# A change to a kernel

A Trainium2 kernel in Tile. Each change is traced through the code before it is run; then its result is given, and at the end why.

## The inputs

From the reference program:

~~~python
D_MODEL = 1024
BATCH = 1
SEQ = 512
DEPTH = 2
N_HEADS = 16
HEAD_DIM = D_MODEL // N_HEADS
D_FF = -(-8 * D_MODEL // (3 * 256)) * 256
N_A_LAYERS = DEPTH // 2
N_B_LAYERS = DEPTH - N_A_LAYERS
BLOCK = 128
ROPE_THETA = 10000.0
NORM_EPS = 1e-6
DILATED_BRANCHES = ((128, 1), (512, 4), (2048, 16))
N_A_LAYERS_2 = DEPTH // 2
N_B_LAYERS_2 = DEPTH - N_A_LAYERS_2
HG_HEADS = 8
HG_DIM = D_MODEL // HG_HEADS
HG_CHUNK = 32
SW_Q_HEADS = 16
SW_KV_HEADS = 4
SW_HEAD_DIM = D_MODEL // SW_Q_HEADS
SW_GROUP = SW_Q_HEADS // SW_KV_HEADS
SW_WINDOW = 128
REL_BUCKETS = 32
REL_MAX_DIST = 128
FFN_DIM = 2816
CONV_WIDTH = 3
ALPHA = (2.0 * DEPTH) ** 0.25
BETA = (8.0 * DEPTH) ** -0.25
LN_EPS = 1e-5
RMS_EPS = 1e-6
_drawn_inputs = setup_inputs
def setup_inputs(seed=0):
    out = dict(first_inputs(seed))
    for name, value in second_inputs(seed + 1).items():
        if name != "x":
            out[name + "_2"] = value
    return out
def setup_inputs(seed=0):
    import zlib
    import numpy as np
    out = dict(_drawn_inputs(seed))
    spreads = {}
    factors = {'norm_mix': 3.402,
     'norm_kv': 8.0,
     'norm_ffn': 3.038,
     'norm_final': 2.821,
     'hgrn_lb_logits_2': 4.947,
     'hgrn_gnorm_w_2': 29.438,
     'swa_sinks_2': 31.274,
     'rel_bias_2': 4.545,
     'ffn_conv_b_2': 8.0}
    for name, (base, spread) in spreads.items():
        noise = np.random.default_rng([zlib.crc32(name.encode()), seed]).standard_normal(out[name].shape)
        drawn = base * np.exp(spread * noise) if base else spread * noise
        out[name] = __import__('jax').numpy.asarray(drawn.astype(out[name].dtype))
    for name, factor in factors.items():
        out[name] = (out[name] * factor).astype(out[name].dtype)
    return out
~~~

## The kernel

This version passes the check below. Parts that the changes do not touch are left out, as marked.

~~~python
import math
import numpy as np
import concourse.bass as bass
from concourse import mybir
F32 = mybir.dt.float32
F32R = mybir.dt.float32r
I32 = mybir.dt.int32
U8 = mybir.dt.uint8
AF = mybir.ActivationFunctionType
ALU = mybir.AluOpType
PSUM = bass.MemoryType.PSUM
P = 128
# ... lines 13 to 23 left out
def plan():
    out = []
    def cols(w, m, ks=range(KT), gain=None):
        out.append((w, [(k, m) for k in ks], gain))
    def rows(w, c, gain=None):
        for k0 in (0, 4):
            out.append((w, [(k, cc) for k in range(k0, k0 + 4) for cc in (c, c + 1)], gain))
    def late_out(w):
        for m in range(8):
            cols(w, m, range(LATE))
        for m0 in range(0, 8, LATE_M):
            out.append((w, [(k, m) for m in range(m0, m0 + LATE_M) for k in range(LATE, KT)], None))
    def gated(wa, ca, wb, cb, wd):
        for f0, nf in CHUNKS:
            for f in range(f0, f0 + nf):
                cols(wa, ca + f)
                cols(wb, cb + f)
# ... lines 41 to 50 left out
    for s in range(4):
        for c in (0, 1):
            cols("kv", 2 * s + c, gain="norm_kv")
        for c in (0, 1):
            cols("q_b", 2 * s + c, gain="norm_mix1")
        rows("kv", 8 + 2 * s, gain="norm_kv")
# ... lines 57 to 89 left out
CONSTS = (("ident", 128), ("ntri", 128), ("causal", 128), ("cos", 512), ("sin", 512), ("lncount", 512),
          ("lvl", 7 * 64), ("hot", 384))
# ... lines 92 to 97 left out
def _shape_constants():
# ... lines 99 to 125 left out
    hot = np.zeros((33, 384))
    hot[np.where(ok, bucket, 0), np.arange(384)] = ok
    hot[32] = np.where(ok, 0.0, NEG)
    put("hot", hot)
    return c
def _lay_out(x, norm_mix, w_qkv_a, w_o_a, norm_kv, w_kv, w_q_b, w_o_b, norm_ffn, w_gate, w_up, w_down,
# ... lines 132 to 142 left out
    blocks = plan()
    w = np.zeros((len(blocks), P, 1024), np.float32)
    for i, (name, tiles, _) in enumerate(blocks):
        m = mats[name]
        for t, (k, c) in enumerate(tiles):
# ... lines 148 to 162 left out
    return {
        "xT": np.ascontiguousarray(x[0].T.reshape(KT, P, S).transpose(1, 0, 2)),
        "w": w, "vecs": v, "consts": _shape_constants(),
        "rel": np.ascontiguousarray(rel_bias_2), "sinks": np.ascontiguousarray(swa_sinks_2),
# ... lines 167 to 170 left out
    def next(self):
        self.i += 1
        return self.items[self.i % len(self.items)]
# ... lines 174 to 179 stand in the diff
        o, w = VOFF[name]
        return self.vecs[:, o:o + w] if j is None else self.vecs[:, o + j:o + j + 1]
    def load_const(self, tile, name, n=P):
        o, w = COFF[name]
        self.nc.gpsimd.dma_start(out=tile, in_=self.A["consts"][0:n, o:o + w])
    def w_dma(self, i):
        if i >= len(self.blocks):
            return
        nc, (name, tiles, gain) = self.nc, self.blocks[i]
        n = len(tiles) * P
        st = self.ring.tile([P, 1024], F32, name="wst", bufs=2)
        nc.sync.dma_start(out=st[:, 0:n], in_=self.A["w"][i, :, 0:n])
        if gain:
            k0 = tiles[0][0]
            nk = len(set(k for k, _ in tiles))
            g = self.vec(gain)[:, k0:k0 + nk]
            v = st[:, 0:n].rearrange("p (k c) -> p k c", k=nk)
            nc.gpsimd.tensor_tensor(out=v, in0=v, in1=g.unsqueeze(2).to_broadcast([P, nk, n // nk]), op=ALU.mult)
        self.staged[i] = st
    def w_split(self, i):
        if i >= len(self.blocks):
            return
        nc = self.nc
        n = len(self.blocks[i][1]) * P
        st = self.staged.pop(i)
        hi = self.ring.tile([P, 1024], F32R, name="whi", bufs=3)
        lo = self.ring.tile([P, 1024], F32R, name="wlo", bufs=3)
        nc.scalar.activation(out=hi[:, 0:n], in_=st[:, 0:n], func=AF.Copy)
# ... lines 208 to 213 stand in the diff
                self.n_dma += 1
            self.w_split(self.n_split)
            self.n_split += 1
# ... lines 217 to 223 stand in the diff
        self.w_ahead(i + ahead)
        return self.split.pop(i)
    def mm3(self, out, lh, ll, rh, rl, start):
        self.mm(out, lh, rh, start)
        self.mm(out, lh, rl, False)
        self.mm(out, ll, rh, False)
    def cols(self, name, ks, rhs, bank, evac, first=True):
        hi, lo = self.w_next(name)
        for t, k in enumerate(ks):
            c = slice(t * P, (t + 1) * P)
            self.mm3(bank, hi[:, c], lo[:, c], rhs[0][:, k, :], rhs[1][:, k, :], t == 0)
            if t % 4 == 3 and t + 1 < len(ks):
                yield
# ... lines 237 to 255 stand in the diff
            out = bank[:, 256 * (i % 2):256 * (i % 2) + 256]
            ts = slice(i * P, (i + 1) * P)
            for k in range(KT):
                hi, lo = wb[k // 4]
                c = slice((k % 4) * 256, (k % 4 + 1) * 256)
                xh, xl = lhs[0][:, k, ts], lhs[1][:, k, ts]
                self.mm(out, xh, hi[:, c], k == 0 and i % 2 == 0)
                self.mm(out, xl, hi[:, c], False)
                self.mm(out, xh, lo[:, c], False)
# ... lines 265 to 271 left out
    def late_b(self, name, rhs, banks, evac):
        nk = KT - LATE
        for m0 in range(0, 8, LATE_M):
            hi, lo = self.w_next(name)
            for j in range(LATE_M):
                bank = banks.next()
                for kk in range(nk):
                    t = nk * j + kk
                    c = slice(t * P, (t + 1) * P)
                    self.mm3(bank, hi[:, c], lo[:, c], rhs[0][:, LATE + kk, :], rhs[1][:, LATE + kk, :], kk == 0)
                evac(m0 + j, bank)
            yield
    def weave(self, lin, n_lin, side, n_side):
        done = 0
        for j in range(n_lin):
            next(lin, None)
            while done < n_side * (j + 1) // n_lin:
                next(side, None)
                done += 1
        run(lin)
# ... lines 292 to 304 stand in the diff
            nc.scalar.activation(out=self.acc, in_=src, func=AF.Square)
# ... lines 306 to 312 stand in the diff
    def rsqrt(self, y, v, t):
        ve = self.nc.vector
        ve.tensor_scalar(out=y.bitcast(I32), in0=v.bitcast(I32), scalar1=-0.5, scalar2=1597463007.0,
                         op0=ALU.mult, op1=ALU.add)
        for _ in range(3):
            ve.tensor_tensor(out=t, in0=y, in1=y, op=ALU.mult)
            ve.scalar_tensor_tensor(out=t, in0=t, scalar=-0.5, in1=v, op0=ALU.mult, op1=ALU.mult)
            ve.scalar_tensor_tensor(out=y, in0=t, scalar=1.5, in1=y, op0=ALU.add, op1=ALU.mult)
    def rms_stats(self):
        nc, bk, sm = self.nc, self.bank[7], self.small
        for i in range(4):
            self.mm(bk[:, 2 * i:2 * i + 2], self.acc[:, i * P:(i + 1) * P], self.ones[:, 0:2], i == 0)
        nc.vector.tensor_scalar(out=sm[:, 0:4], in0=bk[:, 0:8:2], scalar1=1.0 / 1024, scalar2=1e-6,
                                op0=ALU.mult, op1=ALU.add)
# ... lines 327 to 330 left out
    def rms_bcast(self):
        bk = self.bank[7]
        for i in range(4):
            self.mm(bk[:, i * P:(i + 1) * P], self.ones, self.dg[:, i, :], i == 0)
        self.nc.scalar.activation(out=self.r_bc, in_=bk, func=AF.Copy)
    def ln_part(self, m, bank, first):
        nc, x = self.nc, self.x[:, m, :]
        (self.add_alpha if first else self.add_res)(m, bank)
        if m == 0:
            self.mm(self.bank[7], self.mean_w, x, True)
        nc.vector.tensor_tensor(out=x, in0=x, in1=self.bank[7], op=ALU.subtract)
        if m == 0:
            nc.gpsimd.tensor_copy(out=self.acc1, in_=x)
        else:
            nc.gpsimd.tensor_tensor(out=self.acc1, in0=self.acc1, in1=x, op=ALU.add)
# ... lines 346 to 351 stand in the diff
            self.mm(bk[:, 4 * i + 2:4 * i + 4], self.acc[:, ts], self.ones[:, 0:2], False)
        nc.vector.tensor_scalar(out=sm, in0=bk[:, 0:16:2], scalar1=1.0 / 1024, scalar2=None, op0=ALU.mult)
        mu, ms, t, r = sm[:, 0:8:2], sm[:, 1:8:2], self.small2[:, 0:4], self.r_tok
        nc.vector.tensor_tensor(out=t, in0=mu, in1=mu, op=ALU.mult)
        nc.vector.scalar_tensor_tensor(out=ms, in0=ms, scalar=1e-5, in1=t, op0=ALU.add, op1=ALU.subtract)
        self.rsqrt(r, ms, t)
        nc.vector.tensor_tensor(out=mu, in0=mu, in1=r, op=ALU.mult)
        for i in range(4):
# ... lines 360 to 367 stand in the diff
        for i in range(4):
            self.mm(b2[:, i * P:(i + 1) * P], self.ones, self.dg2[:, i, :], i == 0)
        nc.scalar.activation(out=self.r_bc, in_=b2, func=AF.Copy)
        ts = {}
        def scale(m):
            t = ts[m] = self.tmp.tile([P, S], F32, name="sq", bufs=3)
            nc.vector.tensor_tensor(out=t, in0=self.x[:, m, :], in1=bk, op=ALU.mult)
            nc.gpsimd.tensor_tensor(out=t, in0=t, in1=self.r_bc, op=ALU.subtract)
        def affine(m):
            t = ts.pop(m)
            nc.scalar.activation(out=self.x[:, m, :], in_=t, func=AF.Identity, scale=self.vec(g, m), bias=self.vec(b, m))
            if split:
                nc.scalar.activation(out=self.xn[0][:, m, :], in_=t, func=AF.Identity, scale=self.vec(g, m),
                                     bias=self.vec(b, m))
                nc.vector.tensor_tensor(out=self.xn[1][:, m, :], in0=self.x[:, m, :],
                                        in1=self.xn[0][:, m, :].bitcast(F32), op=ALU.subtract)
            else:
                nc.sync.dma_start(out=self.out[:, m, :], in_=self.x[:, m, :])
        for m in range(KT + 2):
            if m < KT:
                scale(m)
            if m >= 2:
# ... lines 390 to 403 stand in the diff
        self.ident = f.tile([P, P], F32, name="ident")
        self.x = f.tile([P, KT, S], F32, name="x")
# ... lines 406 to 413 stand in the diff
        self.load_const(self.ident, "ident")
        self.ones = f.tile([P, P], F32, name="ones")
        nc.vector.memset(self.ones, 1.0)
# ... lines 417 to 420 left out
        self.acc = f.tile([P, S], F32, name="acc")
# ... lines 422 to 426 left out
    def setup2(self):
        nc, f = self.nc, self.fix
        self.lb = f.tile([P, 16], F32, name="lb")
        t = f.tile([P, 32], F32, name="lbt")
        l0, l1 = self.vec("lb0"), self.vec("lb1")
        nc.vector.tensor_tensor(out=t[:, 0:8], in0=l0, in1=l1, op=ALU.max)
        nc.vector.tensor_tensor(out=t[:, 8:16], in0=l0, in1=t[:, 0:8], op=ALU.subtract)
        nc.vector.tensor_tensor(out=t[:, 16:24], in0=l1, in1=t[:, 0:8], op=ALU.subtract)
        nc.scalar.activation(out=t[:, 8:24], in_=t[:, 8:24], func=AF.Exp)
        nc.vector.tensor_tensor(out=t[:, 24:32], in0=t[:, 8:16], in1=t[:, 16:24], op=ALU.add)
        nc.vector.reciprocal(out=t[:, 24:32], in_=t[:, 24:32])
        nc.vector.tensor_tensor(out=self.lb[:, 0:8], in0=t[:, 8:16], in1=t[:, 24:32], op=ALU.mult)
        nc.vector.tensor_scalar(out=self.lb[:, 8:16], in0=self.lb[:, 0:8], scalar1=-1.0, scalar2=1.0,
                                op0=ALU.mult, op1=ALU.add)
    def rel_setup(self):
        f = self.fix2
        self.acc1 = f.tile([P, S], F32, name="acc1")
        self.dg2 = f.tile([P, 4, P], F32, name="dg2")
        self.rel = f.tile([33, 16], F32, name="rel")
        self.hot = f.tile([33, 384], F32, name="hot")
        self.nc.vector.memset(self.rel, 1.0)
        self.nc.gpsimd.dma_start(out=self.rel[0:32, :], in_=self.A["rel"])
        self.load_const(self.hot, "hot", 33)
# ... lines 450 to 459 stand in the diff
    def stick(self):
        nc = self.nc
        lin, zr = Ring(self.bank[0:2]), Ring(self.bank[2:6])
        self.nc.scalar.preload_act_table_set("natural_log_exp_and_others")
        with self.tc.tile_pool(name="stick", bufs=1) as pool:
# ... lines 465 to 468 left out
            nc.vector.tensor_scalar(out=nones, in0=self.ones, scalar1=-1.0, scalar2=None, op0=ALU.mult)
# ... lines 470 to 475 left out
                def f(bank):
                    nc.vector.scalar_tensor_tensor(out=qkv[s][0][:, c, :], in0=bank, scalar=0.125, in1=self.r_bc,
                                                   op0=ALU.mult, op1=ALU.mult)
                return f
            def ev_k(s, c):
                def f(bank):
                    nc.vector.tensor_tensor(out=qkv[s][1][:, c, :], in0=bank, in1=self.r_bc, op=ALU.mult)
                return f
            def ev_v(s):
                def f(i, bank):
                    nc.scalar.activation(out=qkv[s][2][:, i, :], in_=bank, func=AF.Copy,
                                         scale=self.r_tok[:, i:i + 1])
# ... lines 488 to 509 left out
            def s1(p, u):
# ... lines 511 to 517 left out
                for n, (j, o0) in enumerate(UN[u]):
                    for h in (0, 1):
                        hs = slice(64 * h, 64 * h + 64)
                        self.mm(banks[h][:, o0:o0 + S - P * j], k[hs, c, P * j:P * j + P], q[hs, c, P * j:S], n == 0)
                for n, (j, o0) in enumerate(UN[u]):
                    for h in (0, 1):
                        self.mm(banks[h][:, o0:o0 + P], identr, causal, False)
                W, off = UW[u], UOFF[u]
                es = []
                for h in (0, 1):
                    e = pool.tile([P, S], F32, name="e", bufs=2)
                    nc.scalar.activation(out=e[:, 0:W], in_=banks[h][:, 0:W], func=AF.Abs)
                    nc.scalar.activation(out=e[:, 0:W], in_=e[:, 0:W], func=AF.Exp, scale=-1.0)
                    nc.scalar.activation(out=e[:, 0:W], in_=e[:, 0:W], func=AF.Ln, bias=1.0)
                    sp = pool.tile([P, S], F32, name="sp", bufs=2)
                    nc.vector.scalar_tensor_tensor(out=sp[:, 0:W], in0=banks[h][:, 0:W], scalar=0.0, in1=e[:, 0:W],
                                                   op0=ALU.max, op1=ALU.add)
                    hi, lo, _ = st[p][h]
                    nc.vector.tensor_copy(out=hi[:, off:off + W], in_=sp[:, 0:W])
                    nc.vector.tensor_tensor(out=lo[:, off:off + W], in0=sp[:, 0:W], in1=hi[:, off:off + W].bitcast(F32),
                                            op=ALU.subtract)
            def s2(p, u):
                banks = st.pop((p, u))
                W, off = UW[u], UOFF[u]
                for h in (0, 1):
                    for j, o0 in UN[u]:
                        for part in (0, 1):
                            sp = st[p][h][part]
                            n = S - P * j
                            self.mm(banks[h][:, o0:o0 + n], ntri, sp[:, JOFF[j]:JOFF[j] + n], False)
                            for jj in range(j + 1, 4):
                                n = S - P * jj
                                b0 = o0 + P * (jj - j)
                                self.mm(banks[h][:, b0:b0 + n], nones, sp[:, JOFF[jj]:JOFF[jj] + n], False)
                for h in (0, 1):
                    nc.scalar.activation(out=st[p][h][2][:, off:off + W], in_=banks[h][:, 0:W], func=AF.Exp)
            def s3(p):
                v = qkv[p // 2][2]
                ob = self.bank[6]
                for n, j in enumerate((0, 1, 2, 3)):
                    for h in (0, 1):
                        hv = (2 * (p % 2) + h) * 64
                        self.mm(ob[64 * h:64 * h + 64, P * j:S], v[:, j, hv:hv + 64],
                                st[p][h][2][:, JOFF[j]:JOFF[j] + S - P * j], n == 0)
                nc.scalar.activation(out=o[0][:, p, :], in_=ob, func=AF.Copy)
                nc.vector.tensor_tensor(out=o[1][:, p, :], in0=ob, in1=o[0][:, p, :].bitcast(F32), op=ALU.subtract)
# ... lines 564 to 586 left out
    def swiglu(self, l, gain_next):
        nc = self.nc
        lin = Ring(self.bank[0:6])
        with self.tc.tile_pool(name="ffn", bufs=1) as pool:
            h = (pool.tile([P, 8, S], F32R, name="hh"), pool.tile([P, 8, S], F32R, name="hl"))
            hold = {}
            def ev_g(bank):
                a = pool.tile([P, S], F32, name="a", bufs=2)
# ... lines 595 to 600 stand in the diff
                    nc.vector.tensor_tensor(out=b, in0=bank, in1=self.r_bc, op=ALU.mult)
                    nc.vector.tensor_tensor(out=b, in0=b, in1=hold["a"], op=ALU.mult)
                    self.split_act(h, i, b)
                return f
            for ci, (f0, nf) in enumerate(CHUNKS):
# ... lines 606 to 614 left out
                def ev(m):
                    def f(bank):
                        self.add_res(m, bank)
                        if ci == 2:
                            self.rms_prep(m, gain_next)
                    return f
                d = f"down{l}"
                run(self.cols_n((d, d), range(nf), h, (lin.next(), lin.next()), (ev(0), ev(1))))
                for m in range(2, 8):
                    run(self.cols(d, range(nf), h, lin.next(), ev(m)))
    def dilated(self):
        nc = self.nc
        lin, zr, tr = Ring(self.bank[0:2]), Ring(self.bank[2:4]), Ring(self.bank[4:6])
        with self.tc.tile_pool(name="dil", bufs=1) as pool:
            o = (pool.tile([P, KT, S], F32R, name="oh"), pool.tile([P, KT, S], F32R, name="ol"))
            cosr = pool.tile([P, S], F32, name="cosr")
# ... lines 631 to 640 left out
            def ev_rope(dst, c, scale):
                def f(bank):
                    d = dst[:, c, :]
                    t2 = pool.tile([P, S], F32, name="t2", bufs=2)
                    t3 = pool.tile([P, S], F32, name="t3", bufs=2)
                    nc.vector.scalar_tensor_tensor(out=t2, in0=bank, scalar=scale, in1=sinr, op0=ALU.mult, op1=ALU.mult)
                    for a in range(0, P, 32):
                        nc.sync.dma_start(out=t3[a:a + 32, :], in_=t2[a ^ 32:(a ^ 32) + 32, :])
                    nc.vector.scalar_tensor_tensor(out=d, in0=bank, scalar=scale, in1=cosr, op0=ALU.mult, op1=ALU.mult)
                    nc.gpsimd.tensor_tensor(out=d, in0=d, in1=t3, op=ALU.add)
                return f
            def ev_v(s):
                def f(i, bank):
                    nc.scalar.activation(out=qkv[s][2][:, i, :], in_=bank, func=AF.Copy,
                                         scale=self.r_tok[:, i:i + 1])
# ... lines 656 to 672 left out
            def d1(p, i):
# ... lines 674 to 678 left out
                for h in (0, 1):
                    hs = slice(64 * h, 64 * h + 64)
                    self.mm(banks[h][:, 0:W], q[hs, c, P * i:P * i + P], k[hs, c, 0:W], True)
                sm = pool.tile([P, 6], F32, name="sm", bufs=2)
                pr = [pool.tile([P, S], F32, name=f"pr{h}", bufs=LAG + 1) for h in (0, 1)]
                for h in (0, 1):
                    nc.vector.tensor_tensor_reduce(out=pr[h][:, 0:W], in0=banks[h][:, 0:W],
                                                   in1=lnc[:, 384 - P * i:S], scale=1.0, scalar=NEG,
                                                   op0=ALU.add, op1=ALU.max, accum_out=sm[:, h:h + 1])
# ... lines 688 to 696 left out
            def d2(p, i):
                pr = st.pop((p, i))
                for h in (0, 1):
                    bk = tr.next()
                    for j in range(i + 1):
                        nc.tensor.transpose(bk[:, P * j:P * j + P], pr[h][:, P * j:P * j + P], self.ident)
                    for j in range(i + 1):
                        c0 = WOFF[j] + P * (i - j)
                        dst, src = st[p][h][:, c0:c0 + P], bk[:, P * j:P * j + P]
                        if h:
                            nc.vector.tensor_copy(out=dst, in_=src)
                        else:
                            nc.scalar.activation(out=dst, in_=src, func=AF.Copy)
            def d3(p):
                v, ob = qkv[p // 2][2], self.bank[6]
                for j in range(4):
                    for h in (0, 1):
                        hv = (2 * (p % 2) + h) * 64
                        self.mm(ob[64 * h:64 * h + 64, P * j:S], v[:, j, hv:hv + 64],
                                st[p][h][:, WOFF[j]:WOFF[j] + S - P * j], j == 0)
                nc.scalar.activation(out=o[0][:, p, :], in_=ob, func=AF.Copy)
                nc.vector.tensor_tensor(out=o[1][:, p, :], in0=ob, in1=o[0][:, p, :].bitcast(F32), op=ALU.subtract)
# ... lines 719 to 739 left out
    def hgrn(self):
        nc = self.nc
        lin = Ring(self.bank[0:2])
        with self.tc.tile_pool(name="hgrn", bufs=1) as pool:
# ... lines 744 to 749 left out
            nc.vector.tensor_copy(out=lvl.rearrange("p a b -> p (a b)"), in_=t[:, 0:448])
            so = pool.tile([P, 8, P], F32, name="sd")
            nc.gpsimd.memset(so, 0.0)
            hd = {}
            def ev_q(g, c):
                def f(bank):
                    a = pool.tile([P, S], F32, name="a", bufs=2)
                    s_ = pool.tile([P, S], F32, name="s", bufs=1)
                    nc.vector.tensor_tensor(out=a, in0=bank, in1=self.r_bc, op=ALU.mult)
                    nc.scalar.activation(out=s_, in_=a, func=AF.Sigmoid)
                    nc.vector.tensor_tensor(out=hd[g]["q"][:, c, :], in0=a, in1=s_, op=ALU.mult)
                return f
            def ev_f(g, c):
                hh = 2 * g + c
                def f(bank):
                    a = pool.tile([P, S], F32, name="a", bufs=2)
                    s_ = pool.tile([P, S], F32, name="s", bufs=1)
                    nc.vector.tensor_tensor(out=a, in0=bank, in1=self.r_bc, op=ALU.mult)
                    nc.scalar.activation(out=s_, in_=a, func=AF.Sigmoid)
                    nc.vector.tensor_scalar(out=hd[g]["t"][:, c, :], in0=s_, scalar1=self.lb[:, 8 + hh:9 + hh],
                                            scalar2=self.lb[:, hh:hh + 1], op0=ALU.mult, op1=ALU.add)
                    nc.vector.tensor_scalar(out=hd[g]["k"][:, c, :], in0=hd[g]["t"][:, c, :], scalar1=-1.0, scalar2=1.0,
                                            op0=ALU.mult, op1=ALU.add)
                return f
            def ev_v(g):
                def f(i, bank):
                    nc.scalar.activation(out=hd[g]["v"][:, i, :], in_=bank, func=AF.Copy,
                                         scale=self.r_tok[:, i:i + 1])
                return f
            def ev_g(g, c):
                def f(bank):
                    a = pool.tile([P, S], F32, name="a", bufs=2)
                    s_ = pool.tile([P, S], F32, name="s", bufs=1)
                    nc.vector.tensor_tensor(out=a, in0=bank, in1=self.r_bc, op=ALU.mult)
                    nc.scalar.activation(out=s_, in_=a, func=AF.Sigmoid)
                    nc.vector.scalar_tensor_tensor(out=hd[g]["g"][:, c, :], in0=a, scalar=self.vec("gnorm"), in1=s_,
                                                   op0=ALU.mult, op1=ALU.mult)
# ... lines 787 to 810 left out
            def scan(g):
# ... lines 812 to 816 left out
                for h in (0, 1):
                    bk = ring.next()
                    for i in range(4):
                        ts = slice(P * i, P * i + P)
                        self.mm(bk[:, ts], k[:, h, ts], q[:, h, ts], i == 0)
                    nc.vector.copy_predicated(out=so[:, 4 * h:4 * h + 4, :], mask=eye.unsqueeze(1).to_broadcast([P, 4, P]),
                                              data=bk.rearrange("p (a b) -> p a b", a=4))
# ... lines 824 to 828 left out
                for l in range(9):
                    w = 1 << l
                    bk = ring.next()
                    if l < 7:
                        for h in (0, 1):
                            for i in range(4):
                                c0 = 256 * h + 64 * i
                                r = q[:, h, P * i:P * i + P].rearrange("p (b two w) -> p b two w", two=2, w=w)[:, :, 1, :]
                                self.mm(bk[:, c0:c0 + 64].rearrange("p (b w) -> p b w", w=w), k[:, h, P * i:P * i + P], r,
                                        h + i == 0)
                    elif l == 7:
                        for h in (0, 1):
                            for i in (0, 1):
                                c0 = 256 * h + P * i
                                self.mm(bk[:, c0:c0 + P], k[:, h, 256 * i:256 * i + P], q[:, h, 256 * i + P:256 * i + 256],
                                        h + i == 0)
                    else:
                        for h in (0, 1):
                            bk = ring.next()
                            for i in (0, 1):
                                self.mm(bk[:, 256 * i:256 * i + 256], k[:, h, P * i:P * i + P], q[:, h, 256:S], i == 0)
                            nc.scalar.activation(out=so2[:, h].rearrange("p b c -> p (b c)"), in_=bk, func=AF.Copy)
                    if l < 8:
# ... lines 852 to 855 left out
                        nc.gpsimd.tensor_tensor(out=kv[:, :, 0, :], in0=kv[:, :, 0, :],
                                                in1=tv[:, :, 1:2].to_broadcast([P, n, w]), op=ALU.mult)
                        nc.vector.tensor_tensor(out=qv[:, :, 1, :], in0=qv[:, :, 1, :],
                                                in1=tv[:, :, 0:1].to_broadcast([P, n, w]), op=ALU.mult)
# ... lines 860 to 862 left out
                    if l < 7:
                        nc.vector.copy_predicated(
                            out=so.rearrange("p a (b two w) -> p a b two w", two=2, w=w)[:, :, :, 1, :],
                            mask=lvl[:, l, :].rearrange("p (b w) -> p b w", w=w).unsqueeze(1).to_broadcast([P, 8, 64 // w, w]),
                            data=bk.rearrange("p (a b w) -> p a b w", a=8, w=w))
                    elif l == 7:
                        nc.scalar.activation(out=so1.rearrange("p a b c -> p (a b c)"), in_=bk, func=AF.Copy)
                    yield
                ob = [self.bank[6], self.bank[7]]
                for h in (0, 1):
                    vh = slice(P * h, P * h + P)
                    self.mm(ob[h][:, 0:P], v[:, 0, vh], so[:, 4 * h, :], True)
                    self.mm(ob[h][:, P:256], v[:, 0, vh], so1[:, h, 0, :], False)
                    self.mm(ob[h][:, 256:S], v[:, 0, vh], so2[:, h, 0, :], False)
                    self.mm(ob[h][:, P:256], v[:, 1, vh], so[:, 4 * h + 1, :], False)
                    self.mm(ob[h][:, 256:S], v[:, 1, vh], so2[:, h, 1, :], False)
                    self.mm(ob[h][:, 256:384], v[:, 2, vh], so[:, 4 * h + 2, :], False)
                    self.mm(ob[h][:, 384:S], v[:, 2, vh], so1[:, h, 1, :], False)
                    self.mm(ob[h][:, 384:S], v[:, 3, vh], so[:, 4 * h + 3, :], False)
                nrm = []
                for h in (0, 1):
                    sq = self.tmp.tile([P, S], F32, name="sq", bufs=3)
                    nc.scalar.activation(out=sq, in_=ob[h], func=AF.Square)
                    nrm.append(sq)
                yield
                bks = []
                for h in (0, 1):
                    bk = ring.next()
                    self.mm(bk, self.ones, nrm[h], True)
                    bks.append(bk)
                nc.scalar.preload_act_table_set("natural_log_exp_and_others")
                for h in (0, 1):
                    nc.scalar.activation(out=nrm[h], in_=bks[h], func=AF.Ln, scale=1.0 / P, bias=self.eps6)
                for h in (0, 1):
                    nc.scalar.activation(out=nrm[h], in_=nrm[h], func=AF.Exp, scale=-0.5)
                for h in (0, 1):
                    t = pool.tile([P, S], F32, name="a", bufs=2)
                    nc.vector.tensor_tensor(out=t, in0=ob[h], in1=nrm[h], op=ALU.mult)
                    nc.vector.tensor_tensor(out=t, in0=t, in1=d["g"][:, h, :], op=ALU.mult)
                    self.split_act(o, 2 * g + h, t)
                yield
            run(group(0))
            for g in range(1, 4):
                self.weave(group(g), 14, scan(g - 1), 12)
            self.weave(self.late_a("hg_out", o, lin, self.add_alpha), LATE_N, scan(3), 12)
            def fin(m, bank):
                self.ln_part(m, bank, False)
            run(self.late_b("hg_out", o, Ring(self.bank[0:6]), fin))
        self.layer_norm("ln_mix_g0", "ln_mix_b0", fill=lambda: self.rel_rows(range(4, 10)))
    def conv_ffn(self, l, last):
        nc = self.nc
        lin = Ring(self.bank[0:6])
        with self.tc.tile_pool(name="cffn", bufs=1) as pool:
            h = (pool.tile([P, 8, S], F32R, name="hh"), pool.tile([P, 8, S], F32R, name="hl"))
            hold = {}
            def conv(bank, f, name):
                t = pool.tile([P, S], F32, name=name, bufs=2)
                nc.scalar.activation(out=t, in_=bank, func=AF.Identity, scale=self.vec(f"cw{l}2", f), bias=self.vec(f"cb{l}", f))
                for tap, sh in ((1, 1), (0, 2)):
                    nc.vector.scalar_tensor_tensor(out=t[:, sh:S], in0=bank[:, 0:S - sh], scalar=self.vec(f"cw{l}{tap}", f),
                                                   in1=t[:, sh:S], op0=ALU.mult, op1=ALU.add)
                return t
# ... lines 925 to 930 stand in the diff
            def ev_b(f, i):
                def fn(bank):
                    t = conv(bank, FT + f, "b")
# ... lines 934 to 936 left out
            for ci, (f0, nf) in enumerate(CHUNKS):
# ... lines 938 to 944 left out
                def ev(m):
                    def f(bank):
                        if ci == 2:
                            self.ln_part(m, bank, False)
                        else:
                            (self.add_alpha if ci == 0 else self.add_res)(m, bank)
                    return f
                d = f"fo{l}"
                run(self.cols_n((d, d), range(nf), h, (lin.next(), lin.next()), (ev(0), ev(1))))
                for m in range(2, 8):
                    run(self.cols(d, range(nf), h, lin.next(), ev(m)))
        self.layer_norm(f"ln_ffn_g{l}", f"ln_ffn_b{l}", split=not last,
                        fill=None if last else lambda: self.rel_rows(range(10, 16)))
    def window(self):
        nc = self.nc
        lin, zr, tr = Ring(self.bank[0:2]), Ring(self.bank[2:4]), Ring(self.bank[4:6])
        nc.scalar.preload_act_table_set("natural_log_exp_and_others")
        with self.tc.tile_pool(name="win", bufs=1) as pool:
            o = (pool.tile([P, KT, S], F32R, name="oh"), pool.tile([P, KT, S], F32R, name="ol"))
            bias = pool.tile([P, 16, 256], F32, name="bias")
            scr = self.A["rel_scratch"]
            for hh in range(16):
                src = bass.AP(tensor=scr.tensor, offset=scr[hh].offset + 127, ap=[[383, P], [1, 256]])
                nc.sync.dma_start(out=bias[:, hh, :], in_=src)
            sink = pool.tile([P, 16], F32, name="sink")
            nc.sync.dma_start(out=sink, in_=self.A["sinks"].to_broadcast([P, 16]))
# ... lines 971 to 973 left out
            def ev_k(c):
                def f(bank):
                    for n in (0, 1):
                        src = bank[64 * n:64 * n + 64, :]
                        nc.vector.tensor_copy(out=kd[0:64, 2 * c + n, :], in_=src)
                        nc.scalar.activation(out=kd[64:128, 2 * c + n, :], in_=src, func=AF.Copy)
                return f
            def ev_v(i, bank):
                nc.scalar.activation(out=v[:, i, :], in_=bank, func=AF.Copy)
            def ev_q(m):
                def f(bank):
                    qs[m] = pool.tile([P, S], F32, name="q", bufs=4)
                    nc.scalar.activation(out=qs[m], in_=bank, func=AF.Copy, scale=0.125)
                return f
            def d1(p, i):
# ... lines 989 to 994 left out
                for h in (0, 1):
                    hs = slice(64 * h, 64 * h + 64)
                    self.mm(banks[h][:, 0:W], q[hs, P * i:P * i + P], kd[hs, kv, P * j0:P * j0 + W], True)
                sm = pool.tile([P, 8], F32, name="sm", bufs=2)
                pr = [pool.tile([P, 256], F32, name=f"pr{h}", bufs=LAG + 1) for h in (0, 1)]
                for h in (0, 1):
                    nc.vector.tensor_tensor_reduce(out=pr[h][:, 0:W], in0=banks[h][:, 0:W],
                                                   in1=bias[:, 2 * p + h, 256 - W:256], scale=1.0, scalar=NEG,
                                                   op0=ALU.add, op1=ALU.max, accum_out=sm[:, h:h + 1])
# ... lines 1004 to 1006 left out
                nc.vector.tensor_tensor(out=sm[:, 6:8], in0=sk, in1=sm[:, 2:4], op=ALU.add)
# ... lines 1008 to 1011 left out
                nc.vector.tensor_tensor(out=sm[:, 4:6], in0=sm[:, 4:6], in1=sm[:, 6:8], op=ALU.add)
# ... lines 1013 to 1017 left out
            def d2(p, i):
                pr = st.pop((p, i))
                j0 = max(i - 1, 0)
                for h in (0, 1):
                    bk = tr.next()
                    for j in range(j0, i + 1):
                        a = P * (j - j0)
                        nc.tensor.transpose(bk[:, a:a + P], pr[h][:, a:a + P], self.ident)
                    for j in range(j0, i + 1):
                        a = P * (j - j0)
                        c0 = P * (i - j)
                        dst, src = st[p][h][:, j, c0:c0 + P], bk[:, a:a + P]
                        if h:
                            nc.vector.tensor_copy(out=dst, in_=src)
                        else:
                            nc.scalar.activation(out=dst, in_=src, func=AF.Copy)
            def d3(p):
                ob, kv = self.bank[6], p // 2
                for j in range(4):
                    n = min(256, S - P * j)
                    for h in (0, 1):
                        self.mm(ob[64 * h:64 * h + 64, P * j:P * j + n], v[:, j, 64 * kv:64 * kv + 64],
                                st[p][h][:, j, 0:n], j == 0)
                nc.scalar.activation(out=o[0][:, p, :], in_=ob, func=AF.Copy)
                nc.vector.tensor_tensor(out=o[1][:, p, :], in0=ob, in1=o[0][:, p, :].bitcast(F32), op=ALU.subtract)
# ... lines 1043 to 1063 left out
        self.layer_norm("ln_mix_g1", "ln_mix_b1")
    def build(self):
        tc, nc = self.tc, self.nc
        with tc.tile_pool(name="fix", bufs=1) as self.fix, tc.tile_pool(name="ring", bufs=3) as self.ring, \
# ... lines 1068 to 1077 stand in the diff
                        if name == self.stop and name != "ln_ffn1":
                            for m in range(KT):
                                nc.sync.dma_start(out=self.out[:, m, :], in_=self.x[:, m, :])
                            return True
                if block((("attn0", self.stick), ("ffn0", lambda: self.swiglu(0, None)), ("attn1", self.dilated),
# ... lines 1083 to 1088 stand in the diff
def run(g):
    for _ in g:
        pass
def kernel(**inputs):
# ... lines 1093 to 1097 left out
    A = {k[3:]: nc.dram_tensor(k, v.shape, mybir.dt.from_np(v.dtype), kind="ExternalInput").ap() for k, v in arrays.items()}
    out = nc.dram_tensor("out_0_dram", (P, KT, S), F32, kind="ExternalOutput").ap()
    with tile.TileContext(nc) as tc:
        with tc.tile_pool(name="dram", bufs=1, space=bass.MemoryType.DRAM) as dp:
            A["rel_scratch"] = dp.tile([16, P, 384], F32, name="rel_scratch")
            Prog(tc, A, out).build()
# ... lines 1104 to 1106 left out
~~~

## The check

Each version is built for the chip and then run in the instruction-level simulator with its race detector on. The run must end, and the outputs must be finite and agree with the reference within bounds. A version can fail by a data race, a semaphore race, a deadlock, NaN or inf, wrong values, a read of memory that it has not written, or a refusal by the build. The simulator fills memory that was never written with NaN and refuses most reads of bytes that still belong to an earlier tile. Tile gives a tile its slot at its first write; tiles of one tag take their slots in the order in which the code first writes them, while other ready work may be reordered; a deadlock over slots is found when the kernel is built.

## Change 1, to the kernel above

~~~diff
--- before.py
+++ after.py
@@ -174,6 +174,12 @@
 class Prog:
     def __init__(self, tc, A, out, stop=None):
         self.tc, self.nc, self.A, self.out, self.stop = tc, tc.nc, A, out, stop
+    def defer(self, f):
+        self.pend.append(f)
+    def flush(self):
+        pend, self.pend = self.pend, []
+        for f in pend:
+            f()
     def mm(self, out, l, r, start, stop=False):
         self.nc.tensor.matmul(out, lhsT=l, rhs=r, start=start, stop=True, skip_group_check=True)
     def vec(self, name, j=None):
@@ -208,6 +214,7 @@
         nc.vector.tensor_tensor(out=lo[:, 0:n], in0=st[:, 0:n], in1=hi[:, 0:n].bitcast(F32), op=ALU.subtract)
         self.split[i] = (hi, lo)
     def w_ahead(self, i):
+        i = min(i, len(self.blocks) - 1)
         while self.n_split <= i:
             while self.n_dma <= self.n_split + 1:
                 self.w_dma(self.n_dma)
@@ -217,7 +224,7 @@
         while self.n_dma <= i + 2:
             self.w_dma(self.n_dma)
             self.n_dma += 1
-    def w_next(self, name, ahead=1):
+    def w_next(self, name, ahead=2):
         i = self.wi
         self.wi += 1
         assert self.blocks[i][0] == name, (i, self.blocks[i][0], name)
@@ -237,19 +244,18 @@
         evac(bank)
         yield
     def cols_n(self, names, ks, rhs, banks, evacs, mid=None):
-        wa = [self.w_next(n, 0) for n in names]
+        wa = [self.w_next(n, 2 - j) for j, n in enumerate(names)]
         for t, k in enumerate(ks):
             c = slice(t * P, (t + 1) * P)
             for (hi, lo), bank in zip(wa, banks):
                 self.mm3(bank, hi[:, c], lo[:, c], rhs[0][:, k, :], rhs[1][:, k, :], t == 0)
             if mid and k == 6:
                 mid()
-        self.w_ahead(self.wi)
         for bank, evac in zip(banks, evacs):
             evac(bank)
         yield
     def rows(self, name, lhs, banks, evac):
-        wb = [self.w_next(name, 0), self.w_next(name, 1)]
+        wb = [self.w_next(name, 2), self.w_next(name, 1)]
         for i in range(4):
             if i % 2 == 0:
                 bank = banks.next()
@@ -292,13 +298,14 @@
         run(side)
     def split_act(self, dst, j, src, gain=None):
         nc = self.nc
+        hi, lo = dst[0][:, j, :], dst[1][:, j, :]
         if gain is None:
-            nc.scalar.activation(out=dst[0][:, j, :], in_=src, func=AF.Copy)
-            nc.vector.tensor_tensor(out=dst[1][:, j, :], in0=src, in1=dst[0][:, j, :].bitcast(F32), op=ALU.subtract)
+            nc.scalar.activation(out=hi, in_=src, func=AF.Copy)
+            self.defer(lambda: nc.vector.tensor_tensor(out=lo, in0=src, in1=hi.bitcast(F32), op=ALU.subtract))
         else:
-            nc.scalar.activation(out=dst[0][:, j, :], in_=src, func=AF.Copy, scale=gain)
-            nc.vector.scalar_tensor_tensor(out=dst[1][:, j, :], in0=src, scalar=gain, in1=dst[0][:, j, :].bitcast(F32),
-                                           op0=ALU.mult, op1=ALU.subtract)
+            nc.scalar.activation(out=hi, in_=src, func=AF.Copy, scale=gain)
+            self.defer(lambda: nc.vector.scalar_tensor_tensor(out=lo, in0=src, scalar=gain, in1=hi.bitcast(F32),
+                                                              op0=ALU.mult, op1=ALU.subtract))
     def square_sum(self, m, src, eng):
         nc = self.nc
         if m == 0:
@@ -306,7 +313,7 @@
         else:
             sq = self.tmp.tile([P, S], F32, name="sq", bufs=3)
             nc.scalar.activation(out=sq, in_=src, func=AF.Square)
-            eng.tensor_tensor(out=self.acc, in0=self.acc, in1=sq, op=ALU.add)
+            self.defer(lambda: eng.tensor_tensor(out=self.acc, in0=self.acc, in1=sq, op=ALU.add))
     def rms_prep(self, m, gain):
         self.split_act(self.xn, m, self.x[:, m, :], self.vec(gain, m) if gain else None)
         self.square_sum(m, self.x[:, m, :], self.nc.gpsimd)
@@ -346,6 +353,9 @@
         self.square_sum(m, x, nc.vector)
     def layer_norm(self, g, b, split=True, fill=None):
         nc, bk, sm = self.nc, self.bank[7], self.small
+        self.flush()
+        if fill:
+            fill()
         for i in range(4):
             ts = slice(i * P, (i + 1) * P)
             self.mm(bk[:, 4 * i:4 * i + 2], self.acc1[:, ts], self.ones[:, 0:2], i == 0)
@@ -360,8 +370,6 @@
             nc.vector.tensor_scalar(out=self.dg[:, i, :], in0=self.ident, scalar1=r[:, i:i + 1], scalar2=None, op0=ALU.mult)
             nc.gpsimd.tensor_scalar(out=self.dg2[:, i, :], in0=self.ident, scalar1=mu[:, i:i + 1], scalar2=None,
                                     op0=ALU.mult)
-        if fill:
-            fill()
         b2 = self.bank[6]
         for i in range(4):
             self.mm(bk[:, i * P:(i + 1) * P], self.ones, self.dg[:, i, :], i == 0)
@@ -390,14 +398,16 @@
                 affine(m - 2)
     def add_res(self, m, bank):
         self.nc.vector.tensor_tensor(out=self.x[:, m, :], in0=self.x[:, m, :], in1=bank, op=ALU.add)
+        self.flush()
     def add_alpha(self, m, bank):
         self.nc.vector.scalar_tensor_tensor(out=self.x[:, m, :], in0=self.x[:, m, :], scalar=ALPHA, in1=bank,
                                             op0=ALU.mult, op1=ALU.add)
+        self.flush()
     def setup(self):
         nc, tc, A = self.nc, self.tc, self.A
         self.blocks = plan()
         self.wi = self.n_dma = self.n_split = 0
-        self.staged, self.split = {}, {}
+        self.staged, self.split, self.pend = {}, {}, []
         f = self.fix
         self.bank = [self.ps.tile([P, S], F32, name=f"bank{i}") for i in range(8)]
         self.vecs = f.tile([P, NVEC], F32, name="vecs")
@@ -406,8 +416,8 @@
         self.xn = (f.tile([P, KT, S], F32R, name="xh"), f.tile([P, KT, S], F32R, name="xl"))
         nc.scalar.dma_start(out=self.vecs, in_=A["vecs"])
         for k in range(KT):
-            (nc.sync if k % 2 else nc.scalar).dma_start(out=self.x[:, k, :], in_=A["xT"][:, k, :])
-            if k == 1:
+            nc.scalar.dma_start(out=self.x[:, k, :], in_=A["xT"][:, k, :])
+            if k == 0:
                 self.w_dma(0)
                 self.w_dma(1)
                 self.n_dma = 2
@@ -450,10 +460,8 @@
     def rel_rows(self, heads):
         nc = self.nc
         for h in heads:
-            lt = self.fix2.tile([33, P], F32, name="rel_l", bufs=2)
-            nc.vector.tensor_scalar(out=lt, in0=self.ones[0:33, :], scalar1=self.rel[:, h:h + 1], scalar2=None, op0=ALU.mult)
             bk = self.bank[2 + h % 4]
-            self.mm(bk[:, 0:384], lt, self.hot, True)
+            self.mm(bk[:, 0:384], self.rel[:, h:h + 1].to_broadcast([33, P]), self.hot, True)
             r = self.fix2.tile([P, 384], F32, name="rel_r", bufs=2)
             nc.scalar.activation(out=r, in_=bk[:, 0:384], func=AF.Copy)
             nc.sync.dma_start(out=self.A["rel_scratch"][h], in_=r)
@@ -595,6 +603,7 @@
                 nc.vector.tensor_tensor(out=a, in0=bank, in1=self.r_bc, op=ALU.mult)
                 nc.scalar.activation(out=a, in_=a, func=AF.Silu)
                 hold["a"] = a
+                self.flush()
             def ev_u(i):
                 def f(bank):
                     b = pool.tile([P, S], F32, name="b", bufs=2)
@@ -925,6 +934,7 @@
             def ev_a(f):
                 def fn(bank):
                     t = conv(bank, f, "a")
+                    self.flush()
                     nc.scalar.activation(out=t, in_=t, func=AF.Silu)
                     hold["a"] = t
                 return fn
@@ -1068,10 +1078,13 @@
                 tc.tile_pool(name="tmp", bufs=2) as self.tmp, tc.tile_pool(name="ps", bufs=1, space=PSUM) as self.ps:
             with tc.manual_schedule():
                 self.setup()
-                nc.scalar.preload_act_table_set("natural_log_exp_and_others")
                 for m in range(KT):
+                    if m < 3:
+                        self.w_ahead(m)
                     self.rms_prep(m, "norm_mix0")
-                self.setup2()
+                    if m:
+                        self.flush()
+                self.flush()
                 def block(parts):
                     for name, f in parts:
                         f()
@@ -1083,6 +1096,7 @@
                           ("ffn1", lambda: self.swiglu(1, "norm_final")))):
                     return
                 with tc.tile_pool(name="fix2", bufs=1) as self.fix2:
+                    self.setup2()
                     self.rel_setup()
                     block((("ln_mix0", self.hgrn), ("ln_ffn0", lambda: self.conv_ffn(0, False)), ("ln_mix1", self.window),
                            ("ln_ffn1", lambda: self.conv_ffn(1, True))))
~~~

### Trace

1. The hunks, in order.
 - `defer`/`flush` add a list `self.pend` of closures that emit instructions later.
 - `w_ahead` clamps `i`. `w_next` default `ahead` goes 1→2. `cols_n` uses `2 - j` and loses its trailing `w_ahead`. `rows` uses 2, 1. Tags touched: wst (2 slots), whi and wlo (3 each).
 - `split_act` writes the high part at once and defers the low part. `square_sum` defers the `acc` add for m > 0.
 - `layer_norm` flushes, then runs `fill` before the statistics.
 - `add_res` and `add_alpha` flush after their own instruction. `ev_g` and `ev_a` flush too.
 - `setup` creates `pend`, puts all x loads on the ACT queue and starts the weights at k = 0.
 - `rel_rows` drops tile `rel_l` and passes a broadcast `[33, P]` as stationary operand.
 - `build` drops one table preload, interleaves `w_ahead(m)` and flushes, and moves `setup2` into the `fix2` scope.

2. Weight ring. For `w_next` at block i with ahead 2, `w_ahead(i + 2)` splits through i+2. Live in whi/wlo are i, i+1, i+2: three of three slots. Block i+2 takes the slot of i-1, whose matmuls were all emitted earlier, since each `cols` fetches its block at its start. In `rows`, the first call reaches i+2 and the second, at i+1 with ahead 1, also i+2. In `cols_n` with two names, 2 and 1 give the same. The staging loop holds `n_split` and `n_split + 1`, two slots; after the last split the trailing loop reaches i+2 in `w_ahead(i)`, with i already split, so again two. No wait here points at a later instruction.

3. End of the list. The clamp stops `n_split` at the last block. `w_dma` returns for `i >= len(self.blocks)`, so the overshoot of `n_dma` does nothing. In setup, blocks 0 and 1 are staged and `n_dma = 2`; `w_ahead(0)` splits 0 and then stages 2 in slot 0. This closes. A block's gain reads `vecs`, whose load stands before the x loop.

4. Initial norm. m = 0: the low part is deferred, and `acc` is written directly. There is no flush at m = 0. m = 1: high part, Square, two more closures; flush emits xl[0], xl[1] and the add. For m = 2 to 7 each trip flushes its own. The final `self.flush()` finds nothing. One `sq` buffer of three is outstanding at most, so `stick` starts with `xn` and `acc` complete.

5. `rel_rows`. The stationary operand becomes `self.rel[:, h:h+1].to_broadcast([33, P])`, fp32 in SBUF, partitions 0–32 matching `self.hot`. It replaces a product of ones with the same column, so the values agree, row 32 being 1.0 from the memset. A column step of 0 is within the range of steps that the Trainium skill's TensorE page allows even for fast weight load. `setup2` now runs before `rel_setup` and before `hgrn`, the only printed reader of `self.lb`.

6. `fill` moved up in `layer_norm`. Heads use banks 2–5, while the statistics use bank 7 and later bank 6. Bank 7 still holds the mean from `ln_part`, which `fill` never touches. This closes.

7. Now the deferred writes: does each have a flush before its reader? Take `swiglu`, chunk 0. `plan` orders the blocks gate f, up f, ..., then the down blocks, and `w_next` asserts that order. `ev_u(i)` ends in `self.split_act(h, i, b)`. That emits hh[:, i, :] and appends the hl[:, i, :] write. The next tile's `ev_g` then calls `self.flush()`, so hl[:, 0] is emitted during the gate of i = 1, and so on. The b tag has two slots and one pending reader, so it is safe.

8. Last trip of the chunk: i = nf - 1. After its `ev_u` there is no further `ev_g`. The next printed call is `run(self.cols_n((d, d), range(nf), h, ..., (ev(0), ev(1))))`. Inside, `w_next` emits only weight instructions, and `mid` is not passed. The loop reaches k = nf - 1 and `mm3` does `self.mm(out, lh, rl, False)` with rl = `rhs[1][:, nf - 1, :]`. The evacuations come only after the loop, and `ev(0)` reaches `add_res`, whose flush finally emits the write of hl[:, nf - 1].

9. Could an unprinted line between close it? Lines 606 to 614 are left out, but they are unchanged, and the version before has no `flush` method: the old `Prog` runs from `__init__` straight to `mm`. A call to it there would have failed in a passing kernel. `cols` and `w_next` contain no flush in the printed text either. So the matmul stands before the write in program order, and Tile tracks dependencies from that order; it makes the later write wait on the read, not the reverse.

10. What those bytes hold. `h` is allocated in the `ffn` pool, fresh for this block. In chunk 0 nothing has written hl[:, nf - 1, :] under that tile. The bytes either were never written or still carry an earlier tile's data, for instance from the `stick` pool that has just closed. Either way the access is a read before the tile's own first write of that range.

11. Other places with the same shape. `swiglu`'s `ev(m)` calls `add_res` and then `rms_prep(7, ...)`, so xl[:, 7] and the last `acc` add remain pending when the block returns; the next block's reads take a stale xl. That gives finite wrong numbers, judged at the end. `conv_ffn` flushes in `ev_a`; its `ev_b` ending is left out, so its final split is not decided here. `ln_part` is covered by the flush that opens `layer_norm`. The end of `stick` (lines 564 to 586) is unprinted, so whether its last `rms_prep` is also late is not decided here.

12. Ranking. The ring, the clamp, the broadcast operand and the moved `fill` hold up. The late hl write is certain on every schedule, because program order itself is wrong, and it is met in the first feed-forward chunk, before any final comparison. The stale xl[:, 7] would give wrong values only if the run got that far. NaN in the accumulating bank would be a consequence of the same unwritten read. The forecast is that the run stops on a read of bytes that this tile has not written.

Verdict before the run: it reads memory that it has not written, or goes out of bounds (chance of passing: 4 in 100).

### Result

The version deadlocked.

~~~text
DeadlockException: Deadlock detected!
Tile a_10228 (needed by I-10230, InstTensorTensor from kernel.py::767) is waiting for a slot of tag 'a' (without tag= or offset=, a tile's tag is its name) of pool 'hgrn' (bufs=2); all of that tag's slots are held by a_10185, a_10189.
Tile wst_10248 (needed by I-10249, InstDMACopy from kernel.py::197) is waiting for a slot of tag 'wst' (without tag= or offset=, a tile's tag is its name) of pool 'ring' (bufs=2); all of that tag's slots are held by wst_10127, wst_10202.
If the tiles on a line above must be live at the same time, raise bufs= for their tag or give some of them another tag.
  line 1114, in kernel: with tile.TileContext(nc) as tc:
~~~

## Trying a fix

`a_10228`, needed by I-10230 in `ev_q`, finds both `a` slots held by `a_10185` and `a_10189`. Their spacing fits `scan`: tile, two products, high write, second tile. `split_act` now defers each low write, a reader of `t`; `scan` yields without a flush. The next flush stands behind `ev_q`, so the slots wait on later instructions. `wst_10248` follows: the split freeing `wst_10127` is behind that product. `scan` needs a flush after its pair.

The same slip gives the unwritten read of step 8, mended in `cols_n` before its matmuls, and the stale `xl[:, 7]` and `acc` of step 11, mended after each block and before `rms_stats` reads `acc`.

~~~diff
--- before.py
+++ after.py
@@ -246,4 +246,5 @@
     def cols_n(self, names, ks, rhs, banks, evacs, mid=None):
         wa = [self.w_next(n, 2 - j) for j, n in enumerate(names)]
+        self.flush()
         for t, k in enumerate(ks):
             c = slice(t * P, (t + 1) * P)
@@ -327,4 +328,5 @@
             ve.scalar_tensor_tensor(out=y, in0=t, scalar=1.5, in1=y, op0=ALU.add, op1=ALU.mult)
     def rms_stats(self):
+        self.flush()
         nc, bk, sm = self.nc, self.bank[7], self.small
         for i in range(4):
@@ -910,4 +912,5 @@
                     nc.vector.tensor_tensor(out=t, in0=t, in1=d["g"][:, h, :], op=ALU.mult)
                     self.split_act(o, 2 * g + h, t)
+                self.flush()
                 yield
             run(group(0))
@@ -1089,4 +1092,5 @@
                     for name, f in parts:
                         f()
+                        self.flush()
                         if name == self.stop and name != "ln_ffn1":
                             for m in range(KT):
~~~

Both `t` readers now precede the next request for `a`, and two slots still cover the pair inside `scan`. The low parts of `h` are written before the down matmuls, and `xn` and `acc` are complete at block ends. The flushes allocate no tile, so no space total grows. The remaining risk is a left-out reader that none of the four flushes precedes, or a second fault in the later blocks that the deadlock hid; both look small. Chance of passing: 86 in 100.

The patched version passed the check.

The run confirms that the four flushes together let the build finish and the outputs agree, though not on a chip. The patch cures the fault: the postponed reads of both `t` tiles now precede the first `a` asked for after the pair. None was tested alone; the one in `rms_stats` may be spare. The order of events around `ev_q`, and the reason for the `wst` wait, rest partly on left-out lines. Given up is the deferral of both low writes across `scan`'s `yield`; the first still stands behind the second tile's products.

## Why change 1 failed

The rule comes from the message and the code: a slot of a tag is freed only after the last access to the tile that holds it, so under `tc.manual_schedule()` a wait for a slot must not depend on an instruction emitted on the same engine after the waiting one. Before the change, `split_act` emitted the subtraction at once, and both readers of `t` stood before the `yield`.

The second fault, which the build stopped too early to show, has its own rule: Tile takes dependencies from program order, so a read emitted before the write of its bytes is not made to wait for it. The same immediate subtraction protected `hl` and `xl[:, 7]`, and an immediate add protected `acc`.

On a chip. The build stops while the instructions are being ordered, so no program exists and nothing reaches a chip.

The trace in hindsight. No step visited `scan`. Step 7 asked about slots only for `swiglu`: "The b tag has two slots and one pending reader, so it is safe." That was not repeated for every caller of `split_act`, although `scan`, `ev_q`, `ev_f` and `ev_g` are printed and share the tag `a`.

Steps 8 to 10 describe a second fault that the printed code supports. It was not run, because the build stopped first, so step 12's forecast of how the run would stop was wrong. The patched version does not have it: `self.flush()` now precedes the matmuls of `cols_n`. The pending xl[:, 7] and `acc` add of step 11 are also gone, through the flush after each block.

Step 2's "No wait here points at a later instruction" holds for the ring alone. Step 5's appeal to fast weight load does not apply: the Trainium skill's TensorE page excludes FP32 from it.

To carry over. When a change postpones an instruction that reads a pool tile, count for every caller the tiles left pending against that tag's `bufs`, and check that a flush stands before the first write that needs a slot which one of them holds, as well as before each read of the postponed result.
